# A change to a kernel

A Trainium2 kernel in raw Bass. Each change is traced through the code before it is run; then its result is given, and at the end why.

## The inputs

From the reference program:

~~~python
D_MODEL = 2048
BATCH = 1
SEQ = 256
DEPTH = 1
DEC_BATCH = 8
DEC_SEQ = 8
PAST_LEN = 256
PAGE_SIZE = 128
N_HEADS = 16
HEAD_DIM = D_MODEL // N_HEADS
KV_HEADS = 4
Q_PER_KV = N_HEADS // KV_HEADS
IDX_HEADS = 16
IDX_DIM = 64
TOPK_MAX = 256
Q_BLOCK = 64
N_BUCKETS = 32
MAX_DISTANCE = 128
HG_EXPAND = 128
HG_HEADS = D_MODEL // HG_EXPAND
HG_DK = HG_EXPAND
HG_DV = D_MODEL // HG_HEADS
HG_CHUNK = 32
MEM_LEN = 256
X_HEADS = 4
X_HEAD_DIM = D_MODEL // X_HEADS
D_FF = 11 * D_MODEL // 4
CONV_W = 3
EPS = 1e-6
A_WIDTH = N_HEADS * HEAD_DIM
KV_WIDTH = KV_HEADS * HEAD_DIM
B_WIDTH = HG_HEADS * HG_DV
HG_KWIDTH = HG_HEADS * HG_DK
MERGE_WIDTH = A_WIDTH
MIX_SIZES = (A_WIDTH, KV_WIDTH, KV_WIDTH, IDX_HEADS * IDX_DIM, IDX_HEADS, IDX_DIM,
             HG_KWIDTH, HG_KWIDTH, B_WIDTH, B_WIDTH, MERGE_WIDTH, MERGE_WIDTH)
MIX_WIDTH = sum(MIX_SIZES)
kernel_name = 'hybrid_dsa_hgrn2_memxattn_convffn_step'
~~~

The reference program's inputs, by name, type and shape:

~~~text
x_prompt: float32 [1, 256, 2048]
x_sample: float32 [8, 8, 2048]
mem_prompt: float32 [1, 256, 2048]
cache_k: float32 [1, 20, 128, 4, 128]
cache_v: float32 [1, 20, 128, 4, 128]
cache_idx_k: float32 [1, 20, 128, 64]
cache_mem_k: float32 [1, 8, 256, 4, 512]
cache_mem_v: float32 [1, 8, 256, 4, 512]
state_hgrn: float32 [1, 8, 16, 128, 128]
state_conv: float32 [1, 8, 2, 5632]
page_table: int32 [8, 2]
rel_bias: float32 [32, 16]
hg_lb: float32 [2, 2048]
g_pre_mix: float32 [1, 2048]
w_in: float32 [1, 2048, 16464]
hg_norm: float32 [1, 2048]
w_out: float32 [1, 2048, 2048]
g_post_mix: float32 [1, 2048]
g_pre_x: float32 [1, 2048]
g_mem: float32 [1, 2048]
w_xq: float32 [1, 2048, 2048]
w_xk: float32 [1, 2048, 2048]
w_xv: float32 [1, 2048, 2048]
w_xo: float32 [1, 2048, 2048]
g_post_x: float32 [1, 2048]
g_pre_ffn: float32 [1, 2048]
w_up: float32 [1, 2048, 11264]
conv_w: float32 [1, 3, 5632]
conv_b: float32 [1, 5632]
w_down: float32 [1, 5632, 2048]
g_post_ffn: float32 [1, 2048]
~~~

## The kernel

This version passes the check below. Parts that the changes do not touch are left out, as marked.

~~~python
import math
from contextlib import ExitStack
import numpy as np
import concourse.bass as bass
from concourse import mybir
FP32 = mybir.dt.float32
FP32R = mybir.dt.float32r
I32 = mybir.dt.int32
ALU = mybir.AluOpType
ACT = mybir.ActivationFunctionType
AX = mybir.AxisListType
P = 128
D = 2048
KD = D // P
SEQ = 256
DB, DT = 8, 8
NS = DB * DT
T = SEQ + NS
MEM = 256
# ... lines 20 to 28 left out
NB, NHG = 32, 16
# ... lines 30 to 34 left out
R = 4
# ... lines 36 to 40 left out
O_HQ, O_HF, O_HI, O_HG, O_GA, O_GB = 4176, 6224, 8272, 10320, 12368, 14416
DIST0 = PAST + DT - 1
NDIST = 392
# ... lines 44 to 50 stand in the diff
    vec += [(1, 0, A["hg_lb"][0:1]), (1, 16, A["hg_lb"][1:2]), (1, 32, A["conv_b"]), (1, 76, A["conv_w"][0, 0:1]),
            (2, 0, A["conv_w"][0, 1:2]), (2, 44, A["conv_w"][0, 2:3])]
    return [(g, r, v.rearrange("o (k p) -> (o k) p", p=P)) for g, r, v in vec]
CONST = {}
_at = 0
for _name, _cols in (("ident", 128), ("ones", 128), ("level", 8 * 128), ("level_s", 4 * 64), ("causal", 512),
# ... lines 57 to 99 left out
class Steps:
    def __init__(self, eng, sem):
        self.eng, self.sem, self.base, self.n = eng, sem, 0, 0
    def did(self, ins):
        ins.then_inc(self.sem, 1)
        self.n += 1
# ... lines 106 to 111 left out
        self.start, self.per = self.base + self.n, per
# ... lines 113 to 116 left out
def hybrid_layer(nc, A, O, const_dram):
    ctx = ExitStack()
    with ctx:
        def sem(name):
            return ctx.enter_context(nc.semaphore(name))
# ... lines 122 to 125 left out
        hT = ctx.enter_context(nc.sbuf_tensor("h", [P, KD, T], FP32))[:]
# ... lines 127 to 133 left out
        def take(*shape):
            n = int(np.prod(shape))
            a = arena[:, top[0]:top[0] + n]
            top[0] += n
            assert top[0] <= ARENA
            if len(shape) == 2:
                a = a.rearrange("p (a b) -> p a b", a=shape[0])
            elif len(shape) == 3:
                a = a.rearrange("p (a b c) -> p a b c", a=shape[0], b=shape[1])
            return a
        def alias(name, offset, *shape):
            return nc.alloc_sbuf_tensor_at(name, [P] + list(shape), FP32R, offset=offset)[:]
        h_lo = alias("h_low", h_at, KD, T)
        w_lo = alias("w_low", ring_at, R, KD, P)
        SPLIT_AT = ARENA - KD * T - 2 * KD * P
        x_hi = alias("x_high", arena_at + 4 * SPLIT_AT, KD, T)
        w_hi = alias("w_high", arena_at + 4 * (SPLIT_AT + KD * T), 2, KD, P)
        def bank(i, n=1):
            return psum[:, 512 * i:512 * (i + n)]
# ... lines 153 to 156 left out
        ident, ones = const("ident"), const("ones")
# ... lines 158 to 171 left out
        sqbuf = take(2, T)
# ... lines 173 to 177 left out
        zq_lo = alias("zq_low", arena_at + 4 * top[0], KD, T)
        zq = take(KD, T)
# ... lines 180 to 238 left out
        hq = take(T)
        vh = take(3, P)
# ... lines 241 to 243 left out
        a_T = take(3, P)
        eb = take(T)
        qb = take(T)
# ... lines 247 to 252 left out
        gate = take(3, T)
        hgr = take(T)
# ... lines 255 to 266 stand in the diff
        top[0] = MIX + KD * T
        kx = take(2, 2, D)
        assert top[0] <= SPLIT_AT
        kx_slot = [kx[:, 0], kx[:, 1],
                   hT.rearrange("p a b -> p (a b)")[:, 0:2 * D].rearrange("p (m d) -> p m d", m=2)]
# ... lines 272 to 325 left out
        N = type("Semaphores", (), S)
        slab_ready = [sem(f"slab{j}_ready") for j in range(R)]
        k_loaded, v_loaded = [N.k_loaded0, N.k_loaded1], [N.v_loaded0, N.v_loaded1]
        sold_loaded = [N.sold_loaded0, N.sold_loaded1]
# ... lines 330 to 338 left out
        B_IQ, B_K, B_V, B_QQ, B_MEM = 0, 8, 12, 16, 32
        B_HG = 64
        B_OUT = B_HG + 6 * NHG
        B_XQ, B_XO = B_OUT + KD, B_OUT + 2 * KD
        B_UP = B_XO + KD
        B_DOWN = B_UP + 2 * FT
        B_END = B_DOWN + R * KD
        IN_HG, IN_OUT = 0, 4
        IN_XQ = IN_OUT + 4
        IN_XO = IN_XQ + KD
        IN_UP = IN_XO + 4
        FREE = 2
# ... lines 351 to 364 left out
        mem_v = A["cache_mem_v"][0].rearrange("b (m p) h d -> b p m (h d)", p=P)
        hg_in = A["state_hgrn"][0].rearrange("b h c v -> h c b v")
# ... lines 367 to 372 stand in the diff
        @block.sync
        def _(sp):
# ... lines 375 to 377 left out
            def slab(s, j, src):
                sp.wait_ge(N.slab_used, s - (R - 1))
                sp.dma_start(ring[:, j], src).then_inc(slab_ready[j], 16)
# ... lines 381 to 392 left out
            for w, s0 in ((A["w_xk"], B_MEM), (A["w_xv"], B_MEM + 16)):
                w = w[0].rearrange("(k p) n -> p k n", p=P)
                with sp.Fori(0, 4) as it:
                    for j in range(R):
                        sp.wait_ge(N.slab_used, it * R + s0 + j - (R - 1))
                        sp.dma_start(ring[:, j].rearrange("p k n -> p (k n)").rearrange("p (k n) -> p k n", n=512),
                                     w[:, R * j:R * (j + 1), ds(it * 512, 512)]).then_inc(slab_ready[j], 16)
            with sp.Fori(0, NHG // 2) as it:
                for e in range(2):
                    for g, col in enumerate((O_HF, O_HQ, O_HI, O_HG, O_GA, O_GB)):
                        n = 6 * e + g
                        slab(it * 12 + B_HG + n, n % R, w_in[:, :, ds(it * (2 * P) + col + e * P, P)])
                        if g == 4:
                            sp.wait_ge(N.head_done, two_back(it, 2, e))
                            sp.dma_start(s_old[:, e], hg_in[ds(it * 2 + e, 1)].rearrange("o c b v -> (o c) b v"))\
                              .then_inc(sold_loaded[e], 16)
            stretch(B_OUT, 16, A["w_out"][0].rearrange("(k p) n -> p k n", p=P), 0)
            sp.wait_ge(N.head_done, NHG)
            sp.wait_ge(N.state_sent, 32 * NHG)
# ... lines 412 to 414 left out
            def kx_load(i, src):
                slot, _ = kx_item(i)
                sp.dma_start(kx_slot[slot], src).then_inc(kx_loaded[slot], 16)
            sp.wait_ge(N.slab_used, B_XQ + KD)
# ... lines 419 to 446 left out
            with sp.Fori(0, KD) as it:
                for j in range(R):
                    sp.wait_ge(N.slab_used, it * R + B_DOWN + j - (R - 1))
                    sp.dma_start(ring[:, j, 0:DOWN_K], w_down[:, j * DOWN_K:(j + 1) * DOWN_K, ds(it * P, P)])\
                      .then_inc(slab_ready[j], 16)
            sp.wait_ge(N.slab_used, B_DOWN + R * (KD - 1) + 1)
# ... lines 453 to 456 left out
            sp.dma_start(O["y_sample"].rearrange("b t d -> (b t) d"), y_rows[0:NS, 2]).then_inc(N.final_sent, 16)
# ... lines 458 to 463 left out
        def _(pe):
            mm, tr = nc.tensor.matmul, nc.tensor.transpose
            def project(s0, tiles, rhs, n=T):
                with pe.Fori(0, tiles // R) as it:
                    for j in range(R):
                        pe.wait_ge(slab_ready[j], it * 16 + 16 * (s0 // R + 1))
                        pe.wait_ge(N.bank_free, it * R + s0 + j + FREE - 1)
                        for k in range(KD):
                            last = mm(bank(j % 2)[:, 0:n], ring[:, j, k, :], rhs[:, k, :], start=k == 0, stop=k == KD - 1)
                        last.then_inc(N.slab_used, 1)
            def three_products(j, n, lo, split, count, b=None):
                out = bank(j % 2 if b is None else b)[:, 0:T]
                pe.wait_ge(N.slab_hi, n)
                for k in range(KD):
                    mm(out, w_hi[:, j % 2, k, :], x_hi[:, k, :], start=k == 0, stop=False)
                pe.wait_ge(N.slab_lo, n)
                for k in range(KD):
                    mm(out, w_lo[:, j, k, :], x_hi[:, k, :], start=False, stop=False)
                pe.wait_ge(split, count)
# ... lines 483 to 490 stand in the diff
            def project_rows(s_ready, j, free, xx, tiles):
                pe.wait_ge(slab_ready[j], s_ready)
                pe.wait_ge(N.bank_free, free)
                for m, (t0, rows) in enumerate(tiles):
# ... lines 495 to 497 left out
                last.then_inc(N.slab_used, 1)
# ... lines 499 to 541 left out
            mm(bank(4)[:, 64:64 + NS], const("heads_of", H), iwT[0:H, SEQ:T], start=True, stop=True).then_inc(N.iw_T, 1)
# ... lines 543 to 580 left out
            def memory_slab(n):
                j = n % R
                hi = w_hi[:, j % 2].rearrange("p k n -> p (k n)").rearrange("p (k n) -> p k n", n=512)
                lo = w_lo[:, j].rearrange("p k n -> p (k n)").rearrange("p (k n) -> p k n", n=512)
# ... lines 585 to 630 left out
            def sample_attention(b):
# ... lines 632 to 636 left out
                mm(s[:, 0:T], const("spread", NS)[:, b * P:(b + 1) * P], sel_s[0:NS, :], start=True, stop=False,
                   skip_group_check=True)
                for h in range(KVH):
                    q4 = q_b[:, b % 2, 4 * h:4 * h + 4, :].rearrange("p g t -> p (g t)")
                    mm(s[32 * h:32 * h + 32, 0:PAST], q4, ktp[:, h, :], start=False, stop=False, skip_group_check=True)
                    last = mm(s[32 * h:32 * h + 32, PAST:T], q4, kT[:, h, SEQ:T], start=False, stop=True,
                              skip_group_check=True)
# ... lines 644 to 691 left out
            def head(it, e, last_head=False):
                k1 = it * 2 + e + 1
                def tile(g):
                    n = 6 * e + g
                    pe.wait_ge(N.bank_free, it * 12 + B_HG + n + FREE - 1)
                    return n % R, it * 12 + B_HG - B_MEM + n + 1
                def project_one(g):
                    three_products(*tile(g), h_lo, N.in_lo, 4).then_inc(N.slab_used, 1)
                def project_around(g, first, second):
                    j, n = tile(g)
                    out = bank(j % 2)[:, 0:T]
                    pe.wait_ge(N.slab_hi, n)
# ... lines 704 to 706 left out
                    pe.wait_ge(N.slab_lo, n)
# ... lines 708 to 712 left out
                    last.then_inc(N.slab_used, 1)
# ... lines 714 to 716 left out
                pe.wait_ge(N.head_done, it * 2 + e)
                pe.wait_ge(N.bank_free, it * 12 + B_HG + 6 * e + 3 + FREE)
# ... lines 719 to 722 left out
                pe.wait_ge(N.qk_ready, k1)
# ... lines 724 to 733 left out
                pe.wait_ge(N.v_evac, k1)
# ... lines 735 to 738 left out
                def states():
                    pe.wait_ge(N.keN_ready, k1)
                    mm(bank(4)[:, 0:P], keN[:, 0], vh[:, 0], start=True, stop=True).then_inc(N.s1_mm, 1)
                    mm(bank(5)[:, 0:P], keN[:, 1], vh[:, 1], start=True, stop=True)
                    pe.wait_ge(N.vm_ready, k1)
                    for i in range(2):
# ... lines 745 to 762 stand in the diff
                    outputs()
                else:
# ... lines 765 to 773 stand in the diff
            head(NHG // 2 - 1, 0)
            head(NHG // 2 - 1, 1, last_head=True)
            def norm_sums():
# ... lines 777 to 820 stand in the diff
            first_tiles(B_XQ, 0, IN_XQ, 16)
            pe.wait_ge(N.bank_free, B_XQ + KD + FREE)
            def chunk_T(c):
# ... lines 824 to 830 left out
                for x in range(XH):
                    for mt in range(2):
                        at = (x % 2) * MEM + mt * P
# ... lines 834 to 836 left out
            def chunk_scores(c):
# ... lines 838 to 840 left out
                if b < DB:
                    g, e = b // 4, b % 4
                    for x in range(XH):
                        last = mm(bank(g)[32 * x:32 * x + 32, 0:MEM], qm[:, g, 4 * x + dt, 32 * e:32 * e + 32],
                                  kxT[:, c % 3, x], start=e == 0 and dt == 0, stop=e == 3 and dt == XD - 1,
                                  skip_group_check=True)
# ... lines 847 to 894 left out
            def values_T(g):
                pe.wait_ge(N.ox_evac, g + 1)
                for dt in range(XD):
                    last = tr(bank(2 + g)[:, dt * P:(dt + 1) * P], oS[:, g, dt * P:(dt + 1) * P], ident)
                last.then_inc(N.ox_T, 1)
            pe.wait_ge(N.sx_pevac, DB)
            for b in range(DB):
                sample_values(b)
                if b == 5:
# ... lines 904 to 910 stand in the diff
            pe.wait_ge(N.conv_loaded, 16)
            for f in range(FT):
                last = tr(bank(4 + f // 32)[:, (f % 32) * 16:(f % 32) * 16 + 16], conv_rows[0:16, f * P:(f + 1) * P],
                          ident[0:16, 0:16])
            last.then_inc(N.conv_T, 1)
            first_tiles(B_UP, 1, IN_UP, 2 * FT)
            pe.wait_ge(N.y_done, FT)
            with pe.Fori(0, KD // 2) as it:
                for e in range(2):
                    pe.wait_ge(N.bank_free, it * 2 + B_DOWN + e + FREE - 1)
                    for j in range(R):
                        pe.wait_ge(N.y_low, j + 1)
                        pe.wait_ge(N.slab_lo, it * 8 + B_DOWN - B_MEM + 4 * e + j + 1)
# ... lines 924 to 929 left out
                        last.then_inc(N.slab_used, 1)
# ... lines 931 to 950 left out
        def _(dve):
# ... lines 952 to 1049 left out
            def slab_low(n, j):
                dve.wait_ge(N.slab_hi, n - B_MEM + 1)
                V.tensor_tensor(w_lo[:, j], ring[:, j], w_hi[:, j % 2].bitcast(FP32), ALU.subtract).then_inc(N.slab_lo, 1)
# ... lines 1053 to 1056 left out
            def memory_out(n):
                G = n // R
                dve.wait_ge(N.slab_used, B_MEM + n + 1)
                dve.wait_ge(N.out_sent, 96)
                if G:
                    dve.wait_ge(N.memo_sent, 16 * G)
# ... lines 1063 to 1104 left out
            for b in range(DB):
                slab_low(B_MEM + R + H + 1 + b, (b + 1) % R)
                if b % R == R - 1:
                    memory_out(R + H + b)
                sample_logits(b)
                sample_normalise(b)
            for n in range(29, 32):
# ... lines 1112 to 1125 stand in the diff
                k1 = it * 2 + e + 1
                dve.wait_ge(N.pcol_ready, k1)
                dve.wait_ge(N.f_gate, k1)
                V.tensor_scalar(f_e, f_k, pcol[:, e % 2, 1:2], pcol[:, e % 2, 0:1], ALU.mult, ALU.add).then_inc(N.f_ready, 1)
                dve.wait_ge(N.f_ready, k1)
                st.did(V.tensor_scalar(f_k, f_e, -1.0, 1.0, ALU.mult, ALU.add))
            def head(it, e, last_head=False):
                k1 = it * 2 + e + 1
# ... lines 1134 to 1138 left out
                dve.wait_ge(N.logf_ready, k1)
# ... lines 1140 to 1148 left out
                for c0, c1, w in ((0, SEQ, P), (SEQ, T, DT)):
# ... lines 1150 to 1152 left out
                    if c0 == 0:
                        st.did(last)
                last.then_inc(N.d_ready, 1)
                low(2)
                dve.wait_ge(N.e_ready, k1)
                dve.wait_ge(N.bank_free, s0 + 2)
                st.did(V.tensor_tensor(levq[:, 0:LVS], lev[:, 0:LVS], bcast(hq, LVS), ALU.mult))
                st.did(V.tensor_tensor(levq[:, LVS:LV, 0:SEQ], lev[:, LVS:LV, 0:SEQ], bcast(hq[:, 0:SEQ], LV - LVS), ALU.mult))
# ... lines 1161 to 1167 stand in the diff
                    src = (bank(2 + 2 * b, 2) if b < 2 else bank(6)[0:NS, 0:nl * NS]).rearrange("p (l t) -> p l t", l=nl)
                    am = a_m.rearrange("p l t -> p (l t)")[0:rows, 0:nl * w].rearrange("p (l t) -> p l t", l=nl)
                    dve.wait_ge(N.a_mm, it * 6 + 3 * e + b + 1)
                    st.then(V.tensor_tensor(am, src, level if b < 2 else level_s, ALU.mult))
                    last = V.tensor_reduce(a_T[0:rows, b, 0:w], am.rearrange("p l t -> p t l"), AX.X, ALU.add)
                    if b < 2:
                        st.then(last)
                last.then_inc(N.aT_ready, 1)
# ... lines 1176 to 1183 stand in the diff
                for b in range(DB):
                    at = SEQ + (b + 1) * DT
                    last = V.scalar_tensor_tensor(s_new[:, b], s_old[:, e, b], eb[:, at - 1:at],
# ... lines 1187 to 1192 stand in the diff
                    forget(it, e + 1)
                dve.wait_ge(N.r_seed, k1)
                dve.wait_ge(N.v_ready, k1)
# ... lines 1196 to 1198 left out
                dve.wait_ge(N.gate_ready, k1)
                st.then(V.tensor_tensor(o_n, o_n, gate[:, 1], ALU.mult))
                st.then(V.tensor_tensor(gate[:, 0], gate[:, 0], zq[:, ds(it * 2 + e, 1)].rearrange("p o t -> p (o t)"), ALU.mult))
                V.tensor_tensor(zq[:, ds(it * 2 + e, 1)].rearrange("p o t -> p (o t)"), gate[:, 0], o_n, ALU.add)\
                    .then_inc(N.head_done, 1)
# ... lines 1204 to 1209 stand in the diff
                st.enter(it, 2 * HEAD_STEPS)
                head(it, 0)
                head(it, 1)
            st.leave(NHG // 2 - 1)
            head(NHG // 2 - 1, 0)
            head(NHG // 2 - 1, 1, last_head=True)
            dve.wait_ge(N.head_done, NHG)
# ... lines 1217 to 1226 stand in the diff
                c = slice(8 * half, 8 * half + 8)
                if half == 0:
                    dve.wait_ge(N.slab_hi, n - B_MEM + 1)
                ins = V.tensor_tensor(w_lo[:, j, c], ring[:, j, c], w_hi[:, j % 2, c].bitcast(FP32), ALU.subtract)
                if half:
                    ins.then_inc(N.slab_lo, 1)
# ... lines 1233 to 1242 left out
            def between(i, nv, g_pre, mmv, in_hi, s0):
                inverse_root(2, nv, mmv, s0 + 1)
                dve.wait_ge(N.xT_back, 16)
                def add(q):
                    st.then(V.tensor_tensor(chunk(hT, q), chunk(hT, q), bcast(rstd, 4), ALU.mult))
                    V.tensor_tensor(chunk(xT, q), chunk(xT, q), chunk(hT, q), ALU.add).then_inc(N.n_x, 1)
                def low_rows(q):
                    dve.wait_ge(N.n_x, 4 * i + q + 1)
                    for f in range(4 * q, 4 * q + 4):
                        dve.wait_ge(N.in_hi, in_hi + f + 1)
                        V.scalar_tensor_tensor(h_lo[:, f], xT[:, f], g_pre[:, f:f + 1], x_hi[:, f].bitcast(FP32),
                                               ALU.mult, ALU.subtract).then_inc(N.h_low, 1)
                add(0)
                add(1)
                low_rows(0)
                add(2)
                low_rows(1)
                add(3)
                low_rows(2)
                low_rows(3)
                inverse_root(3, nv + 1, mmv + KD)
            def post_norm(nv, g_post, mmv):
                inverse_root(2, nv, mmv)
# ... lines 1266 to 1272 stand in the diff
                dve.wait_ge(N.kx_T, c + 1)
                if c >= 3:
                    dve.wait_ge(N.sx_mm, c - 2)
# ... lines 1276 to 1284 left out
            for n in range(KD):
                if n + 2 < KD and n < 2:
                    slab_low(B_XQ + n + 2, n + 2)
                dve.wait_ge(N.slab_used, B_XQ + n + 1)
# ... lines 1289 to 1310 left out
            for qt in range(2):
                dve.wait_ge(N.px_exp, 4 * qt + 4)
                st.then(V.reciprocal(smx2[:, qt, :], smx2[:, 4 + qt, :]))
                V.tensor_tensor(pp[:, qt], pp[:, qt], smx2[:, qt, :].rearrange("p (x o) -> p x o", o=1)
# ... lines 1315 to 1321 stand in the diff
            st.did(V.tensor_copy(conv_old.rearrange("p f c -> p (f c)")[:, 0:512], bank(4)))
            V.tensor_copy(conv_old.rearrange("p f c -> p (f c)")[:, 512:FT * 16], bank(5)[:, 0:FT * 16 - 512])\
                .then_inc(N.conv_evac, 1)
            st.did(V.memset(a_ext[:, :, 0:2], 0.0))
            st.sync()
            def conv_gate(it, e, more, ba=0, bz=1):
                f1 = it * 2 + e + 1
                s1 = it * R + B_UP + 2 * e + 1
                def scaled_a():
                    dve.wait_ge(N.slab_used, s1)
# ... lines 1332 to 1339 left out
                dve.wait_ge(N.bank_free, it * 4 + B_UP + 2 * e + 1 + FREE)
# ... lines 1341 to 1352 left out
                dve.wait_ge(N.slab_used, s1 + 1)
# ... lines 1354 to 1360 left out
                dve.wait_ge(N.bank_free, s1 + 1 + FREE)
# ... lines 1362 to 1407 left out
        def _(act):
# ... lines 1409 to 1478 left out
            def slab_high(j, ready):
                act.wait_ge(slab_ready[j], ready)
                F(w_hi[:, j % 2], ring[:, j], ACT.Copy).then_inc(N.slab_hi, 1)
# ... lines 1482 to 1491 left out
            def memory_evac(n):
                act.wait_ge(N.slab_used, B_MEM + n + 1)
                if n % R == R - 1:
                    G = n // R
# ... lines 1496 to 1501 left out
            def send(n):
                if n % R == R - 1:
                    G = n // R
# ... lines 1505 to 1531 left out
            def sample_prob_out(b):
# ... lines 1533 to 1535 left out
                F(probT[0:NS, b % 2, PAST:384], bank(5)[0:NS, PAST:384], ACT.Copy).then_inc(N.p_evac, 1)
# ... lines 1537 to 1577 left out
            memory_evac(30)
            memory_evac(31)
            send(31)
# ... lines 1581 to 1594 stand in the diff
            act.wait_ge(N.o_evac, H + DB)
            first_highs(B_HG)
            input_high(hT)
            act.wait_ge(N.memo_sent, 128)
            def forget(it, e):
                s0 = it * 12 + B_HG + 6 * e
                act.wait_ge(N.slab_used, s0 + 1)
                F(f_e, bank((6 * e) % 2)[:, 0:T], ACT.Exp, scale=-1.0).then_inc(N.bank_free, 1)
                act.wait_ge(N.bank_free, s0 + FREE + 1)
                st.then(F(f_e, f_e, ACT.Ln, bias=ones[:, 0:1]))
                F(f_k, f_e, ACT.Exp, scale=-1.0).then_inc(N.f_gate, 1)
            def head(it, e, last_head=False):
                k1 = it * 2 + e + 1
# ... lines 1608 to 1614 left out
                act.wait_ge(N.slab_used, s0 + 2)
                F(hq, b(1)[:, 0:T], ACT.Copy).then_inc(N.bank_free, 1)
                high(1)
                act.wait_ge(N.f_ready, k1)
                F(eb, f_e, ACT.Ln).then_inc(N.logf_ready, 1)
                act.wait_ge(N.slab_used, s0 + 3)
                act.wait_ge(N.head_done, it * 2 + e)
                F(vf, b(2)[:, 0:T], ACT.Copy).then_inc(N.bank_free, 1)
                high(2)
                act.wait_ge(N.d_ready, k1)
# ... lines 1625 to 1627 left out
                F(eb, f_b, ACT.Exp).then_inc(N.e_ready, 1)
                act.wait_ge(N.slab_used, s0 + 4)
                st.did(F(hgr, b(3)[:, 0:T], ACT.Copy))
                F(gate[:, 2], b(3)[:, 0:T], ACT.Exp, scale=-1.0).then_inc(N.bank_free, 1)
                act.wait_ge(N.v_T, k1)
                st.did(F(vh[:, 0:2], bank(7)[:, 0:2 * P].rearrange("p (m c) -> p m c", m=2), ACT.Copy))
                F(vh[0:NS, 2], bank(7)[0:NS, 2 * P:3 * P], ACT.Copy).then_inc(N.v_evac, 1)
                high(3)
                act.wait_ge(N.slab_used, s0 + 5)
                F(gate[:, 0], b(4)[:, 0:T], ACT.Exp, scale=-1.0).then_inc(N.bank_free, 1)
                high(4)
                act.wait_ge(N.ke_T, k1)
                st.did(F(keN[:, 0:2], bank(7)[:, 0:2 * P].rearrange("p (m c) -> p m c", m=2), ACT.Copy))
                F(keN[0:NS, 2], bank(7)[0:NS, 2 * P:3 * P], ACT.Copy).then_inc(N.keN_ready, 1)
                act.wait_ge(N.slab_used, s0 + 6)
                F(gate[:, 1], b(5)[:, 0:T], ACT.Exp, scale=-1.0).then_inc(N.bank_free, 1)
                act.wait_ge(N.bank_free, s0 + FREE + 6)
                F(gate, gate, ACT.Ln, bias=ones[:, 0:1]).then_inc(N.gate_log, 1)
# ... lines 1646 to 1653 stand in the diff
                    forget(it, e + 1)
                act.wait_ge(N.v_ready, k1)
                st.then(F(o_r, osq, ACT.Ln))
                F(o_r, o_r, ACT.Exp, scale=-0.5).then_inc(N.r_seed, 1)
            act.preload_act_table_set("natural_log_exp_and_others")
            forget(0, 0)
            with act.Fori(0, NHG // 2 - 1) as it:
# ... lines 1661 to 1666 left out
            def seed(nv):
                act.wait_ge(N.n_var, nv)
                st.then(F(rstd, var, ACT.Ln))
                F(rstd, rstd, ACT.Exp, scale=-0.5).then_inc(N.n_seed, 1)
            def between(i, nv, g_pre, s0):
                seed(nv)
                def squares(q):
                    F(zq[:, 4 * q:4 * q + 4], xT[:, 4 * q:4 * q + 4], ACT.Square).then_inc(N.n_sq, 1)
                for q in range(4):
                    act.wait_ge(N.n_x, 4 * i + q + 1)
                    for f in range(4 * q, 4 * q + 4):
                        F(x_hi[:, f], xT[:, f], ACT.Copy, scale=g_pre[:, f:f + 1]).then_inc(N.in_hi, 1)
                    if q:
                        squares(q - 1)
                squares(3)
# ... lines 1682 to 1689 stand in the diff
            for n in range(B_XQ + 3, B_XQ + KD):
                act.wait_ge(N.slab_used, n - 1)
                slab_high(n % R, 16 * (n // R + 1))
            act.wait_ge(N.qm_zero, 1)
            act.wait_ge(N.bank_free, B_XQ + KD + FREE)
            for b in range(DB):
                g, e = b // 4, b % 4
                F(qm[:, g, :, 32 * e + DT * e:32 * e + DT * (e + 1)], qx[:, :, SEQ + b * DT:SEQ + (b + 1) * DT], ACT.Copy)\
# ... lines 1698 to 1709 left out
            for qt in range(2):
                act.wait_ge(N.px_max, qt + 1)
                for x in range(XH):
                    F(pp[:, qt, x], bank(4 + 2 * qt + x // 2)[:, (x % 2) * MEM:(x % 2 + 1) * MEM], ACT.Exp,
                      bias=smx2[:, 2 + qt, x:x + 1], scale=X_S, accum_out=smx2[:, 4 + qt, x:x + 1]).then_inc(N.px_exp, 1)
            for x in range(XH):
                act.wait_ge(N.px_T, x + 1)
                F(ppT[:, x % 2], bank(2 + x % 2), ACT.Copy).then_inc(N.px_evac, 1)
                for dt in range(XD):
                    n = x * XD + dt
                    act.wait_ge(N.vx_mm, n + 1)
                    F(qx[:, n, 0:SEQ], bank(4 + n % 2)[:, 0:SEQ], ACT.Copy).then_inc(N.vx_evac, 1)
# ... lines 1722 to 1736 left out
            def conv_input(it, e, more, first=False):
                s0 = it * 4 + B_UP + 2 * e
                ready = it * 16 + 16 * ((B_UP + 2 * e + 2) // R + 1)
# ... lines 1740 to 1790 left out
        def _(pool):
            G = nc.gpsimd
# ... lines 1793 to 1835 left out
            def bias_and_mask(u):
                if u >= 2:
                    pool.wait_ge(N.s_read, u - 1)
                G.tensor_tensor(bm[:, u % 2, 0:P], toep[:, u, P:SEQ], sel_p[:, 0, 0:P], ALU.add).then_inc(N.bm_ready, 1)
                G.tensor_tensor(bm[:, u % 2, P:384], toep[:, u], sel_p[:, 1, :], ALU.add).then_inc(N.bm_ready, 1)
# ... lines 1841 to 1858 left out
            def head(it, e, last_head=False):
                k1 = it * 2 + e + 1
                pool.wait_ge(N.head_done, it * 2 + e)
                if not last_head:
                    head_parameters(it, e + 1)
                pool.wait_ge(N.v_evac, k1)
                G.tensor_tensor(v_m[0:NS], vh[0:NS, 2].rearrange("p (o v) -> p o v", o=1).broadcast_to([NS, DB, P]),
                                const("seq_of", NS).rearrange("p (b o) -> p b o", o=1).broadcast_to([NS, DB, P]),
                                ALU.mult).then_inc(N.vm_ready, 1)
                pool.wait_ge(N.st_ready, k1)
                pool.dma_start(hg_out_p[ds(it * 2 + e, 1)].rearrange("o c v -> (o c) v"), s2).then_inc(N.state_sent, 16)
# ... lines 1870 to 1875 stand in the diff
                head(it, 1)
            head(NHG // 2 - 1, 0)
            head(NHG // 2 - 1, 1, last_head=True)
            def add_residual():
                for f in range(KD):
                    pool.wait_ge(N.n_t, f + 1)
                    G.tensor_tensor(xT[:, f], xT[:, f], hT[:, f], ALU.add).then_inc(N.n_x, 1)
            pool.wait_ge(N.xT_back, 16)
            pool.wait_ge(N.head_done, NHG)
            pool.wait_ge(N.state_sent, 32 * NHG)
            G.memset(qm, 0.0).then_inc(N.qm_zero, 1)
            pool.wait_ge(N.slab_used, B_XQ + KD)
            G.memset(pxm, 0.0).then_inc(N.qm_zero, 1)
            pool.wait_ge(N.h_low, 2 * KD)
# ... lines 1890 to 1892 left out
            with pool.Fori(0, FT // 2) as it:
                for e in range(2):
                    f = ds(it * 2 + e, 1)
                    pool.wait_ge(N.y_done, two_back(it, 2, e))
                    G.tensor_copy(pcf[:, e], conv_par[:, f, :].rearrange("p o c -> p (o c)")).then_inc(N.ctx_ready, 1)
# ... lines 1898 to 1902 left out
            pool.wait_ge(N.state_sent, 32 * NHG)
# ... lines 1904 to 1925 left out
~~~

## The check

Each version is built for the chip and then run in the instruction-level simulator with its race detector on. The run must end, and the outputs must be finite and agree with the reference within bounds. A version can fail by a data race, a semaphore race, a deadlock, NaN or inf, wrong values, a read of memory that it has not written, or a refusal by the build. The simulator fills memory that was never written with NaN and refuses most reads of bytes that still belong to an earlier tile.

## Change 1, to the kernel above

~~~diff
--- before.py
+++ after.py
@@ -44,7 +44,7 @@
 PAR_ROWS = (P, 120, 88)
 PAR_DMAS = 14
 BIAS_DMAS = 1 + 2 * H
-HEAD_STEPS = 36
+HEAD_STEPS = 37
 def parameter_rows(A):
     vec = [(0, 16 * i, A[n]) for i, n in enumerate(("g_pre_mix", "hg_norm", "g_post_mix", "g_pre_x", "g_mem",
                                                     "g_post_x", "g_pre_ffn", "g_post_ffn"))]
@@ -255,12 +255,15 @@
         osq = take(T)
         o_n = take(T)
         o_r = take(T)
+        oz = sqbuf[:, 0, 0:P]
         vf = o_n
         pcol = take(2, 3)
         assert top[0] <= SPLIT_AT
         top[0] = CONST["causal"][0]
         s_old = take(2, DB, P)
         f_e = take(T)
+        qz = take(2 * (P + DT))
+        qz_cols = qz.rearrange("p (h x) -> p h x", h=2)[:, :, 0:P].rearrange("p h (i c) -> p h i c", c=32)[:, :, :, 0:DT]
         assert top[0] <= CONST["scan_keep"][0]
         top[0] = BASE
         qx = take(KD, T)
@@ -367,6 +370,7 @@
         hg_out_s = O["new_hgrn_sample"][0].rearrange("b h c v -> h c b v")
         hg_out_p = O["new_hgrn_prompt"][0, 0]
         iq_cols = iq_s.rearrange("p b (j t) -> p b j t", t=DT)
+        row_of_token = ident.rearrange("p (i h t) -> p h i t", h=4, t=DT)[:, 0:2]
         def two_back(it, per, g):
             return it * per + max(g - 1, 0)
         block = ctx.enter_context(nc.Block())
@@ -483,8 +487,52 @@
                 for k in range(KD):
                     last = mm(out, w_hi[:, j % 2, k, :], lo[:, k, :], start=False, stop=k == KD - 1)
                 return last
+            def by_chunks(s0, tiles, lo, hi_ready, lo_ready, between=None):
+                n0 = s0 - B_MEM
+                def high_part(j, q):
+                    if j == 0:
+                        hi_ready(q)
+                    if q == 0:
+                        pe.wait_ge(N.slab_lo, n0 + j + 1)
+                    for k in range(4 * q, 4 * q + 4):
+                        mm(bank(j)[:, 0:T], w_hi[:, j, k, :], x_hi[:, k, :], start=k == 0, stop=False)
+                        mm(bank(j)[:, 0:T], w_lo[:, j, k, :], x_hi[:, k, :], start=False, stop=False)
+                def low_part(j, q):
+                    if j == 0:
+                        lo_ready(q)
+                    for k in range(4 * q, 4 * q + 4):
+                        last = mm(bank(j)[:, 0:T], w_hi[:, j, k, :], lo[:, k, :], start=False, stop=k == KD - 1)
+                    if q == 3:
+                        last.then_inc(N.slab_used, 1)
+                pe.wait_ge(N.bank_free, s0 + FREE + tiles - 2)
+                pe.wait_ge(N.slab_hi, n0 + tiles)
+                for q in range(4):
+                    high_part(0, q)
+                    if q and tiles > 1:
+                        high_part(1, q - 1)
+                    if q:
+                        low_part(0, q - 1)
+                    if q > 1 and tiles > 1:
+                        low_part(1, q - 2)
+                    if between is not None and q > 1:
+                        between(q - 2)
+                if between is not None:
+                    between(2)
+                if tiles > 1:
+                    high_part(1, 3)
+                    low_part(1, 2)
+                low_part(0, 3)
+                if tiles > 1:
+                    low_part(1, 3)
+            def chunk_waits(ready, at, per=1):
+                return lambda q: pe.wait_ge(ready, at + per * (q + 1))
+            def next_tiles(s0, lo, split, count):
+                for j in range(2, R):
+                    three_products(j, s0 - B_MEM + j + 1, lo, split, count, b=4 + j).then_inc(N.slab_used, 1)
             def project_split(s0, tiles, lo, split, count):
-                with pe.Fori(0, tiles // R) as it:
+                by_chunks(s0, 2, lo, chunk_waits(N.in_hi, count - 4), chunk_waits(split, count - 4))
+                next_tiles(s0, lo, split, count)
+                with pe.Fori(1, tiles // R) as it:
                     for j in range(R):
                         pe.wait_ge(N.bank_free, it * R + s0 + j + FREE - 1)
                         three_products(j, it * R + s0 - B_MEM + j + 1, lo, split, count).then_inc(N.slab_used, 1)
@@ -745,18 +793,21 @@
                         r = slice(32 * i, 32 * i + 32)
                         last = mm(bank(2 + i)[:, 0:512], keN[r, 2], v_m[r, 4 * i:4 * i + 4, :], start=True, stop=True)
                     last.then_inc(N.st_mm, 1)
+                    pe.wait_ge(sold_loaded[e], it * 16 + 16)
+                    for hf in range(2):
+                        for i in range(4):
+                            last = mm(bank(7)[32 * i:32 * i + 32, 0:P], qz[:, P * hf + 32 * i:P * hf + 32 * i + 32],
+                                      s_old[:, e, 4 * hf + i], start=hf == 0, stop=hf == 1, skip_group_check=True)
+                    last.then_inc(N.st_mm, 1)
                 def outputs():
                     o = bank(6)
                     mm(o[:, 0:P], vh[:, 0], a_T[:, 0], start=True, stop=True)
                     mm(o[:, P:SEQ], vh[:, 1], a_T[:, 1], start=True, stop=False)
-                    pe.wait_ge(N.s1_ready, k1)
+                    pe.wait_ge(N.s1_ready, 2 * k1 - 1)
                     mm(o[:, P:SEQ], s1, qb[:, P:SEQ], start=False, stop=True)
-                    mm(o[:, SEQ:T], vh[0:NS, 2], a_T[0:NS, 2, 0:NS], start=True, stop=False, skip_group_check=True)
-                    pe.wait_ge(sold_loaded[e], it * 16 + 16)
-                    for b in range(DB):
-                        c = slice(SEQ + b * DT, SEQ + (b + 1) * DT)
-                        last = mm(o[:, c], s_old[:, e, b], qb[:, c], start=False, stop=b == DB - 1, skip_group_check=True)
-                    last.then_inc(N.o_mm, 1)
+                    mm(o[:, SEQ:T], vh[0:NS, 2], a_T[0:NS, 2, 0:NS], start=True, stop=False)
+                    pe.wait_ge(N.s1_ready, 2 * k1)
+                    mm(o[:, SEQ:T], oz, row_of_token, start=False, stop=True).then_inc(N.o_mm, 1)
                 pe.wait_ge(N.aT_ready, k1)
                 if last_head:
                     states()
@@ -765,9 +816,7 @@
                     project_around(6, states, outputs)
                 pe.wait_ge(N.osq_ready, k1)
                 mm(bank(7)[:, 0:T], ones, osq, start=True, stop=True).then_inc(N.ss_mm, 1)
-            pe.wait_ge(N.in_hi, IN_OUT)
-            pe.wait_ge(N.bank_free, B_HG + FREE)
-            three_products(0, B_HG - B_MEM + 1, h_lo, N.in_lo, 4).then_inc(N.slab_used, 1)
+            by_chunks(B_HG, 1, h_lo, chunk_waits(N.in_hi, IN_HG), chunk_waits(N.in_lo, IN_HG))
             with pe.Fori(0, NHG // 2 - 1) as it:
                 head(it, 0)
                 head(it, 1)
@@ -777,44 +826,17 @@
                 mm(bank(2)[:, 0:T], ones, sqacc, start=True, stop=True).then_inc(N.n_mm, 1)
             def first_tiles(s0, i, in_hi, tiles):
                 n0 = s0 - B_MEM
-                def low_part(j, q):
-                    for k in range(4 * q, 4 * q + 4):
-                        last = mm(bank(j)[:, 0:T], w_hi[:, j, k, :], h_lo[:, k, :], start=False, stop=k == KD - 1)
-                    return last
                 def sums(q):
                     pe.wait_ge(N.n_sq, 4 * i + q + 1)
                     for f in range(4 * q, 4 * q + 4):
                         mm(bank(3)[:, 0:T], ones, zq[:, f], start=f == 0, stop=f == KD - 1).then_inc(N.n_mm, 1)
-                def low_parts(q):
-                    pe.wait_ge(N.h_low, KD * i + 4 * q + 4)
-                    for j in range(2):
-                        last = low_part(j, q)
-                        if q == 3:
-                            last.then_inc(N.slab_used, 1)
-                pe.wait_ge(N.bank_free, s0 + FREE)
-                pe.wait_ge(N.slab_hi, n0 + 2)
-                for q in range(4):
-                    pe.wait_ge(N.in_hi, in_hi + 4 * q + 4)
-                    for j in range(2):
-                        pe.wait_ge(N.slab_lo, n0 + j + 1)
-                        for k in range(4 * q, 4 * q + 4):
-                            mm(bank(j)[:, 0:T], w_hi[:, j, k, :], x_hi[:, k, :], start=k == 0, stop=False)
-                            mm(bank(j)[:, 0:T], w_lo[:, j, k, :], x_hi[:, k, :], start=False, stop=False)
-                    if q:
-                        low_parts(q - 1)
-                    if q >= 2:
-                        sums(q - 2)
-                sums(2)
-                low_parts(3)
+                by_chunks(s0, 2, h_lo, chunk_waits(N.in_hi, in_hi, 4), chunk_waits(N.h_low, KD * i, 4), sums)
                 sums(3)
-                for j in range(2, R):
-                    three_products(j, n0 + j + 1, h_lo, N.h_low, KD * (i + 1), b=4 + j).then_inc(N.slab_used, 1)
+                next_tiles(s0, h_lo, N.h_low, KD * (i + 1))
                 with pe.Fori(1, tiles // R) as it:
                     for j in range(R):
                         pe.wait_ge(N.bank_free, it * R + s0 + j + FREE - 1)
                         three_products(j, it * R + n0 + j + 1, h_lo, N.h_low, KD * (i + 1)).then_inc(N.slab_used, 1)
-            pe.wait_ge(N.head_done, NHG)
-            pe.wait_ge(N.in_hi, IN_XQ)
             project_split(B_OUT, 16, zq_lo, N.in_lo, 8)
             pe.wait_ge(N.sq_added, KD)
             norm_sums()
@@ -904,7 +926,6 @@
                     values_T(0)
             values_T(1)
             pe.wait_ge(N.vx_evac, KD + 2)
-            pe.wait_ge(N.in_hi, IN_UP)
             project_split(B_XO, 16, zq_lo, N.in_lo, 12)
             pe.wait_ge(N.sq_added, 2 * KD)
             norm_sums()
@@ -1112,14 +1133,14 @@
                 slab_low(B_MEM + n, n % R)
             memory_out(31)
             dve.wait_ge(N.o_evac, H + DB)
-            def input_low(src, lo, q0, n0):
-                for q in range(4):
+            def input_low(src, lo, n0, chunks=range(4)):
+                for q in chunks:
                     c = slice(4 * q, 4 * q + 4)
                     dve.wait_ge(N.in_hi, n0 + q + 1)
                     V.tensor_tensor(lo[:, c], src[:, c], x_hi[:, c].bitcast(FP32), ALU.subtract).then_inc(N.in_lo, 1)
             for j in range(2):
                 slab_low(B_HG + j, j)
-            input_low(hT, h_lo, 0, IN_HG)
+            input_low(hT, h_lo, IN_HG)
             def bcast(a, n):
                 return a.rearrange("p (o t) -> p o t", o=1).broadcast_to([P, n, a.shape[1]])
             def forget(it, e):
@@ -1161,7 +1182,9 @@
                 st.did(V.tensor_tensor(lev[:, 0:LVS], lev[:, 0:LVS], bcast(f_k, LVS), ALU.mult))
                 st.did(V.tensor_tensor(lev[:, LVS:LV, 0:SEQ], lev[:, LVS:LV, 0:SEQ], bcast(f_k[:, 0:SEQ], LV - LVS), ALU.mult))
                 st.did(V.tensor_tensor(ke, ke, f_k, ALU.mult))
-                V.tensor_tensor(qb[:, P:T], eb[:, P:T], hq[:, P:T], ALU.mult).then_inc(N.qk_ready, 1)
+                st.did(V.tensor_tensor(qz_cols, eb[:, SEQ:T].rearrange("p (h i t) -> p h i t", h=2, t=DT),
+                                       hq[:, SEQ:T].rearrange("p (h i t) -> p h i t", h=2, t=DT), ALU.mult))
+                V.tensor_tensor(qb[:, P:SEQ], eb[:, P:SEQ], hq[:, P:SEQ], ALU.mult).then_inc(N.qk_ready, 1)
                 low(3)
                 for b in range(3):
                     rows, nl, w = (P, LV + 1, P) if b < 2 else (NS, LVS + 1, NS)
@@ -1176,8 +1199,8 @@
                 low(4)
                 dve.wait_ge(N.gate_log, k1)
                 V.tensor_tensor(gate[:, 1], gate[:, 1], gate[:, 2], ALU.add).then_inc(N.gate_sum, 1)
-                dve.wait_ge(N.st_mm, k1)
-                dve.wait_ge(N.s1_ready, k1)
+                dve.wait_ge(N.st_mm, 2 * k1 - 1)
+                dve.wait_ge(N.s1_ready, 2 * k1 - 1)
                 dve.wait_ge(N.state_sent, it * 64 + 32 * e)
                 dve.wait_ge(sold_loaded[e], it * 16 + 16)
                 st.did(V.scalar_tensor_tensor(s2, s1, eb[:, SEQ - 1:SEQ], bank(5)[:, 0:P], ALU.mult, ALU.add))
@@ -1187,6 +1210,8 @@
                                                   bank(2 + b // 4)[:, (b % 4) * P:(b % 4 + 1) * P], ALU.mult, ALU.add)
                 last.then_inc(N.st_ready, 1)
                 low(5)
+                if last_head:
+                    input_low(zq, zq_lo, IN_OUT, range(1))
                 dve.wait_ge(N.ss_mm, k1)
                 V.tensor_scalar(osq, bank(7)[:, 0:T], 1.0 / P, EPS, ALU.mult, ALU.add).then_inc(N.v_ready, 1)
                 if not last_head:
@@ -1204,6 +1229,7 @@
                 if not last_head:
                     low(6)
             dve.wait_ge(N.memo_sent, 128)
+            dve.wait_ge(N.idx_zero, 3)
             slab_low(B_HG + 2, 2)
             forget(0, 0)
             with dve.Fori(0, NHG // 2 - 1) as it:
@@ -1217,10 +1243,12 @@
             def squares_split(s0, i):
                 st.then(V.memset(sqacc, 0.0))
                 for f in range(KD):
+                    if f < 2:
+                        slab_low(s0 + f + 2, f + 2)
                     dve.wait_ge(N.bank_free, s0 + FREE + f + 1)
                     V.tensor_tensor(sqacc, sqacc, sqbuf[:, f % 2], ALU.add).then_inc(N.sq_added, 1)
                     dve.wait_ge(N.sq_added, i * KD + f + 1)
-                    if f < KD - 1:
+                    if 2 <= f < KD - 1:
                         slab_low(s0 + f + 2, (f + 2) % R)
                 slab_low_part(s0 + KD + 1, 1, 0)
             def slab_low_part(n, j, half):
@@ -1266,7 +1294,7 @@
                 for f in range(KD):
                     V.scalar_tensor_tensor(hT[:, f], hT[:, f], g_post[:, f:f + 1], rstd, ALU.mult, ALU.mult)\
                         .then_inc(N.n_t, 1)
-            input_low(zq, zq_lo, 4, IN_OUT)
+            input_low(zq, zq_lo, IN_OUT, range(1, 4))
             squares_split(B_OUT, 0)
             between(0, 1, G_PRE_X, 1, IN_XQ, B_XQ)
             def chunk_evac(c):
@@ -1315,7 +1343,7 @@
                                 .broadcast_to([P, XH, MEM]), ALU.mult).then_inc(N.px_prob, 1)
             for j in range(2):
                 slab_low(B_XO + j, j)
-            input_low(qx, zq_lo, 8, IN_XO)
+            input_low(qx, zq_lo, IN_XO)
             squares_split(B_XO, 1)
             between(1, 3, G_PRE_FFN, 1 + KD + 1, IN_UP, B_UP)
             dve.wait_ge(N.conv_T, 1)
@@ -1581,14 +1609,18 @@
             def evacuate_split(s0, i, gain):
                 for f in range(KD):
                     n = s0 + f + 2
+                    b = f % 2 if f not in (2, 3) else 4 + f
                     act.wait_ge(N.slab_used, s0 + f + 1)
-                    F(hT[:, f], bank(f % 2)[:, 0:T], ACT.Copy, scale=gain[:, f:f + 1])
+                    if f < 2:
+                        slab_high(n % R, 16 * (n // R + 1))
+                    F(hT[:, f], bank(b)[:, 0:T], ACT.Copy, scale=gain[:, f:f + 1])
                     if f >= 2:
                         act.wait_ge(N.sq_added, i * KD + f - 1)
-                    F(sqbuf[:, f % 2], bank(f % 2)[:, 0:T], ACT.Square).then_inc(N.bank_free, 1)
-                    slab_high(n % R, 16 * (n // R + 1))
-            def input_high(src, heads=0):
-                for q in range(4):
+                    F(sqbuf[:, f % 2], bank(b)[:, 0:T], ACT.Square).then_inc(N.bank_free, 1)
+                    if f >= 2:
+                        slab_high(n % R, 16 * (n // R + 1))
+            def input_high(src, heads=0, chunks=range(4)):
+                for q in chunks:
                     if heads:
                         act.wait_ge(N.head_done, heads * (q + 1))
                     F(x_hi[:, 4 * q:4 * q + 4], src[:, 4 * q:4 * q + 4], ACT.Copy).then_inc(N.in_hi, 1)
@@ -1646,8 +1678,13 @@
                 high(5)
                 act.wait_ge(N.s1_mm, k1)
                 F(s1, bank(4)[:, 0:P], ACT.Copy).then_inc(N.s1_ready, 1)
+                act.wait_ge(N.st_mm, 2 * k1)
+                F(oz, bank(7)[:, 0:P], ACT.Copy).then_inc(N.s1_ready, 1)
                 act.wait_ge(N.gate_sum, k1)
                 F(gate[:, 0:2], gate[:, 0:2], ACT.Exp, scale=-1.0).then_inc(N.gate_ready, 1)
+                if last_head:
+                    act.wait_ge(N.slab_used, B_OUT)
+                    input_high(zq, 4, range(3))
                 act.wait_ge(N.o_mm, k1)
                 F(osq, bank(6)[:, 0:T], ACT.Square).then_inc(N.osq_ready, 1)
                 if not last_head:
@@ -1682,8 +1719,7 @@
                 act.wait_ge(N.slab_used, s0 + 1)
                 slab_high((s0 + 2) % R, 16 * ((s0 + 2) // R + 1))
                 seed(nv + 1)
-            act.wait_ge(N.slab_used, B_OUT)
-            input_high(zq, heads=4)
+            input_high(zq, 4, range(3, 4))
             act.wait_ge(N.state_sent, 32 * NHG)
             evacuate_split(B_OUT, 0, G_POST_MIX)
             between(0, 1, G_PRE_X, B_XQ)
@@ -1870,6 +1906,7 @@
                 pool.dma_start(hg_out_s[ds(it * 2 + e, 1)].rearrange("o c b v -> (o c) b v"), s_new)\
                     .then_inc(N.state_sent, 16)
             pool.wait_ge(N.o_evac, H + DB)
+            G.memset(qz, 0.0).then_inc(N.idx_zero, 1)
             head_parameters(0, 0)
             with pool.Fori(0, NHG // 2 - 1) as it:
                 head(it, 0)
~~~

### Trace

1. Hunks in order.
- `HEAD_STEPS` goes from 36 to 37.
- `oz` is a view of `sqbuf[:, 0, 0:P]`; `qz` takes 272 columns behind `f_e`; `qz_cols` is a strided view of it.
- `row_of_token` is a strided view of `ident`.
- PE gains `by_chunks`, `chunk_waits` and `next_tiles`; `project_split` is rebuilt on them (banks 0, 1, 6, 7; `in_hi`, `in_lo`, `slab_hi`, `slab_lo`, `bank_free`).
- `states` writes q·s_old to bank 7 with a second `st_mm`; `outputs` uses `oz` and waits on a doubled `s1_ready`.
- `by_chunks` replaces the first `B_HG` product and the body of `first_tiles`; the waits `head_done NHG`, `in_hi IN_XQ` and `in_hi IN_UP` go.
- DVE: `input_low` takes chunks, `qz_cols` is written, counts are doubled, chunk 0 of `zq_lo` moves into the last head, `idx_zero` 3 is awaited, and `squares_split` is reordered.
- ACT: `evacuate_split` uses banks 6 and 7, `oz` is copied, and chunks 0 to 2 of `input_high(zq)` move into the last head.
- Pool: memset of `qz`, incrementing `idx_zero`.

2. Do the `qz` indices agree? Half h starts at 136h, and block i at 136h + 32i holds 8 columns. PE reads `P * hf + 32 * i`, 32 wide. For hf=0, i=3 the window is 96..127 with data at 96..103. For hf=1, i=0 the window is 128..159 with data at 136..143. The result lands on row 32i + 8h + t, and the state is `s_old[:, e, 4 * hf + i]`, so b = 4h + i. `row_of_token` picks column 32i + 8h + t in order (h, i, t), which is token order. Unwritten window columns are zero by `G.memset(qz, 0.0)`. The indices agree.

3. Does `start=hf == 0` in bank 7 damage a neighbour's sum? The Trainium skill's PSUM page has `first_mm` clear the bank on the written quadrants only. Each i writes one quadrant, and hf=1 comes after all four starts and accumulates. Sound. The 3-D moving operand into a flat output has the same form as `v_m[r, 4*i:4*i+4, :]` into 512 columns; the new operand has one dimension more, and its 64 elements match the output.

4. Who else holds bank 7? PE enters `states` after `keN_ready`, which ACT increments on its last bank 7 copy. ACT's read waits `st_mm` 2*k1, and its copy gives `s1_ready` 2*k1. PE's later sums into bank 7 wait `osq_ready`, later on ACT. For k1=1 the values are 1 and 2, for k1=8 15 and 16, for k1=16 31 and 32. DVE's waits at 2*k1 - 1 need the first increment, which follows the three banks it reads. PE issues and completes matmuls in order, so these counts are exact.

5. Can `oz` or `qz` be overwritten while read? PE's read of `oz` precedes `o_mm`; ACT waits `o_mm` before its next head, and `evacuate_split` waits `slab_used`, which is later on PE. DVE's next `qz` write follows its own `head_done`, which depends on `ss_mm`, after `outputs`. Pool's memset is ordered by `idx_zero` 3; the earlier increments of that semaphore are left out. One `st.did` is added per head, matching 37.

6. Early `zq` split: last head, ACT waits `slab_used` 160 and `head_done` 4, 8, 12 while 15 heads are done. `in_hi` goes 5, 6, 7, then 8 after `head_done` 16. DVE's chunk 0 needs `in_hi` 5, and what ACT needs from DVE before it, `gate_sum` included, is issued earlier by DVE, so no cycle. `zq_lo` shares the bytes of `zq`, but head 15 touches only row 15 while chunk 0 is rows 0..3. No conflict there.

7. Banks 6 and 7 in `next_tiles` have no `bank_free` wait. For `B_OUT`, the fourth chunk wait is `in_hi` 8, which lies behind `head_done` 16, after the last reads of both banks. Evacuation of f=2 and f=3 reads banks 4 + f, that is 6 and 7. Tile 4 returns to bank 0 at `bank_free` s0 + 5, which is the evacuation of f=2. Matching. In `by_chunks` the entry count s0 + 2 frees banks 0 and 1; with one tile it is s0 + 1 for bank 0.

8. Reordered slabs: PE's tile 2 needs `slab_hi` n0 + 3. ACT gives it at f=0 after `slab_used` s0 + 1, when tile 0 has released `w_hi[:, 0]`. DVE's low part at f=0 waits only on that. No cycle.

9. Now the counts in `project_split`: `chunk_waits(N.in_hi, count - 4)` and `chunk_waits(split, count - 4)`. Does one count serve both semaphores?
- `B_OUT`: count 8. `in_lo` 5..8; `in_hi` 5..8, with `IN_OUT = 4`. Right.
- `B_XO`: count 12. `in_lo` 9..12, the third group of four: right. `in_hi` 9..12 as well.
- The constants say otherwise: `IN_XQ = IN_OUT + 4` = 8, `IN_XO = IN_XQ + KD` = 24, `IN_UP = IN_XO + 4` = 28. `between` gives 16 increments, one per f, in `x_hi[:, f] ... .then_inc(N.in_hi, 1)`.

So at `B_XO` `in_hi` stands at 24 before the split of `qx` begins, and waits for 9..12 are already met. The values needed are 25..28. The removed line `pe.wait_ge(N.in_hi, IN_UP)`, value 28, was what held PE.

10. Does another wait close this? Before `high_part(0, 0)` PE has `vx_evac` KD + 2, `bank_free` s0 + 2, `slab_hi` n0 + 2 and `slab_lo` n0 + 1.
- `vx_evac` says that attention values have been copied out, not split.
- `slab_lo` comes from `slab_low(B_XO + j, j)`, which DVE issues before `input_low(qx, zq_lo, IN_XO)`, so it carries no news of `x_hi`.
- `slab_hi` covers the weights. ACT's lines around the `B_XO` input are left out; at `B_HG` the order is `first_highs(B_HG)` then `input_high(hT)`, under which `slab_hi` is met before the copy of x. If the unseen lines had the opposite order, the wait would cover it.
- The first `in_lo` wait, 9, stands in `low_part(0, 0)`, issued after `high_part(0, 0)`, `high_part(0, 1)` and `high_part(1, 0)`. It would also order chunk 0 only.

Thus PE reads `x_hi[:, 0:8]` for `B_XO` while ACT's `F(x_hi[:, 4 * q:4 * q + 4], src...)` writes it, with no edge between. The bytes hold the old XQ input, so they are not unwritten memory; a stale read would also give wrong values, but the unordered access is met first.

11. The remaining `by_chunks` callers: `B_HG` uses `IN_HG` 0 for `in_hi` and `in_lo`, 1..4, right. `first_tiles` uses `in_hi + 4 * (q + 1)` and `KD * i + 4 * (q + 1)`, which match the per-row increments: 12..24 for XQ and 32..44 for UP. Only the second `project_split` is off.

12. Weighing: the head rewrite is consistent on the printed lines. The certain defect is the `in_hi` count at `B_XO`, 9..12 where 25..28 is needed, after its guard was removed. The forecast is a data race on `x_hi` between ACT's write and PE's matmul read; wrong values would come only behind it. The one escape is an unseen ACT order that puts the input split before the weight splits.

Verdict before the run: it fails with a data race (chance of passing: 6 in 100).

### Result

The version read memory that it had not written, or went out of bounds.

~~~text
RuntimeError: Attempt to read data for sbuf tensor x_high_51 (id: 12) accessed memory that's potentially conflicting with
  - arena (line 128, 
~~~

## Trying a fix

Step 9 found it: at `B_XO`, `N.in_hi` waits are 9..12, not 25..28. The cut message, a read of `x_high` against `arena`, fits: likely attention data reused those bytes. Passing `IN_OUT` and `IN_XO` separately mends the counts; the other printed `by_chunks` callers are right.

~~~diff
--- before.py
+++ after.py
@@ -530,6 +530,6 @@
                 for j in range(2, R):
                     three_products(j, s0 - B_MEM + j + 1, lo, split, count, b=4 + j).then_inc(N.slab_used, 1)
-            def project_split(s0, tiles, lo, split, count):
-                by_chunks(s0, 2, lo, chunk_waits(N.in_hi, count - 4), chunk_waits(split, count - 4))
+            def project_split(s0, tiles, lo, split, count, in_hi):
+                by_chunks(s0, 2, lo, chunk_waits(N.in_hi, in_hi), chunk_waits(split, count - 4))
                 next_tiles(s0, lo, split, count)
                 with pe.Fori(1, tiles // R) as it:
@@ -838,5 +838,5 @@
                         pe.wait_ge(N.bank_free, it * R + s0 + j + FREE - 1)
                         three_products(j, it * R + n0 + j + 1, h_lo, N.h_low, KD * (i + 1)).then_inc(N.slab_used, 1)
-            project_split(B_OUT, 16, zq_lo, N.in_lo, 8)
+            project_split(B_OUT, 16, zq_lo, N.in_lo, 8, IN_OUT)
             pe.wait_ge(N.sq_added, KD)
             norm_sums()
@@ -927,5 +927,5 @@
             values_T(1)
             pe.wait_ge(N.vx_evac, KD + 2)
-            project_split(B_XO, 16, zq_lo, N.in_lo, 12)
+            project_split(B_XO, 16, zq_lo, N.in_lo, 12, IN_XO)
             pe.wait_ge(N.sq_added, 2 * KD)
             norm_sums()
~~~

At `B_XO` each high part now waits for 25..28, so it follows ACT's copy of its own chunk; at `B_OUT` the counts stay 5..8. ACT's split does not depend on these products, so no cycle is expected. The remaining risk is a fault hidden behind the first, in bank reuse at the start of `B_XO`, where PE no longer holds the first product until all four chunks are ready. The printed waits speak against one. Chance of passing: 85 in 100.

The patched version passed the check.

The run confirms that waits of 5 to 8 at `B_OUT` and 25 to 28 at `B_XO` let the whole version pass; it does not show which buffer held the bytes, where the try guessed at attention data, and the patched version was not run on a chip. The patch cures the fault and gives up no part of the change: the chunked start stays. Bank reuse at `B_XO` passed with it but was not tested alone. Not every high part waits, as the try has it: `high_part` waits only for `j == 0`, and tile 1's part of a chunk is covered because PE issues it after tile 0's. ACT's split of `qx` is in left-out lines, so its place at 25 to 28 is read from `IN_XO`, `IN_UP` and DVE's `input_low(qx, zq_lo, IN_XO)`, and that it does not depend on these products is not shown by printed lines.

## Why change 1 failed

Each threshold has to be counted on its own semaphore. The rule comes from the code: `count` is the tally of `in_lo`, while `between` also adds 16 increments to `in_hi`, so the two tallies agree at `B_OUT` and part before `B_XO`. Before the change, `pe.wait_ge(N.in_hi, IN_UP)` protected these reads.

A chip would be harmed too (not run): the Trainium skill's architecture overview says that engines synchronize only through semaphores, so PE may multiply stale bytes.

The trace in hindsight. Step 9 found the faulty line with the right numbers, and step 10 rightly followed the unguarded reads of `x_hi[:, 0:8]`. The later chunks were exposed as well: `high_part(0, 2)` and `high_part(0, 3)` are issued behind `in_lo` waits that cover only chunk 0 and chunks 0 and 1. The error is in step 10: "The bytes hold the old XQ input, so they are not unwritten memory". Nobody had checked who wrote those bytes after the query projection. The printed alias `x_hi = alias("x_high", arena_at + 4 * SPLIT_AT, KD, T)` lies inside `arena`. Pool also holds `G.memset(pxm, 0.0)` until `pool.wait_ge(N.slab_used, B_XQ + KD)`, the moment when that projection has finished reading `x_hi`, which hints at reuse of projection space. The placement of `pxm` is left out, so this stays a hint, but it was enough to withdraw the claim.

Step 12 built on it and ranked a race first, where the run refused the read itself. Its escape, an ACT order with the input split before the weights, did not save the run. The patched version passed with only the `in_hi` thresholds changed, so the check showed no second fault behind them.

To carry over. When one helper replaces a fixed wait and derives two semaphores' thresholds from one count, work out both counts at every call site. When a wait proves too low on an aliased buffer, also ask who last wrote those bytes and under which name before choosing between a race and a foreign read.
